# A change to a kernel

A Trainium2 kernel in Tile. Each change is traced through the code before it is run; then its result is given, and at the end why.

## The inputs

From the reference program:

~~~python
D_MODEL = 1024
BATCH = 1
SEQ = 1024
DEPTH = 1
HEAD_DIM = 64
D_MIX = D_MODEL
A_WIDTH = D_MIX // 4
A_HEADS = A_WIDTH // HEAD_DIM
B_WIDTH = D_MIX // 2
B_HEADS = B_WIDTH // HEAD_DIM
B_KV_HEADS = B_HEADS // 4
B_GROUP = B_HEADS // B_KV_HEADS
WINDOW = 128
C_WIDTH = D_MIX // 4
C_HEADS = C_WIDTH // HEAD_DIM
CHUNK = 64
D_FF = (11 * D_MODEL) // 4
CONV_WIDTH = 3
PLE_DIM = 256
ROPE_THETA = 10000.0
EPS = 1e-6
PART_SIZES = [A_WIDTH, A_WIDTH, A_WIDTH, A_WIDTH,
              B_WIDTH, B_KV_HEADS * HEAD_DIM, B_KV_HEADS * HEAD_DIM,
              C_WIDTH, C_WIDTH, C_WIDTH, C_WIDTH]
D_IN = int(sum(PART_SIZES))
SPLITS = [int(v) for v in np.cumsum(PART_SIZES)[:-1]]
kernel_name = "hybrid_hgrn2_swa_retention_trunk"
_drawn_inputs = setup_inputs
def setup_inputs(seed: int = 0) -> dict:
    key = jax.random.key(seed)
    ks = jax.random.split(key, 20)
    nrm = lambda k, shape, scale: jax.random.normal(k, shape, jnp.float32) * scale
    x = nrm(ks[0], (BATCH, SEQ, D_MODEL), 1.0)
    p = nrm(ks[1], (DEPTH, BATCH, SEQ, PLE_DIM), 1.0)
    offset = jax.random.randint(ks[2], (BATCH, 1), 0, 4096, dtype=jnp.int32)
    positions = (offset + jnp.arange(SEQ, dtype=jnp.int32)[None, :]).astype(jnp.int32)
    return {
        "x": x,
        "p": p,
        "positions": positions,
        "attn_norm": 1.0 + nrm(ks[3], (DEPTH, D_MODEL), 0.02),
        "w_in": nrm(ks[4], (DEPTH, D_MODEL, D_IN), D_MODEL ** -0.5),
        "hgrn_lb": nrm(ks[5], (DEPTH, A_WIDTH), 0.5),
        "hgrn_gnorm": 1.0 + nrm(ks[6], (DEPTH, A_WIDTH), 0.02),
        "attn_sinks": nrm(ks[7], (DEPTH, B_HEADS), 1.0),
        "w_out": nrm(ks[8], (DEPTH, D_MIX, D_MODEL), 0.5 * D_MIX ** -0.5),
        "ffn_norm": 1.0 + nrm(ks[9], (DEPTH, D_MODEL), 0.02),
        "w_gate": nrm(ks[10], (DEPTH, D_MODEL, D_FF), D_MODEL ** -0.5),
        "w_up": nrm(ks[11], (DEPTH, D_MODEL, D_FF), D_MODEL ** -0.5),
        "conv_w": nrm(ks[12], (DEPTH, CONV_WIDTH, D_FF), CONV_WIDTH ** -0.5),
        "conv_b": nrm(ks[13], (DEPTH, D_FF), 0.02),
        "w_down": nrm(ks[14], (DEPTH, D_FF, D_MODEL), 0.5 * D_FF ** -0.5),
        "ple_norm": 1.0 + nrm(ks[15], (DEPTH, D_MODEL), 0.02),
        "w_ple_gate": nrm(ks[16], (DEPTH, D_MODEL, D_MODEL), D_MODEL ** -0.5),
        "w_ple_proj": nrm(ks[17], (DEPTH, PLE_DIM, D_MODEL), 0.5 * PLE_DIM ** -0.5),
        "final_norm": 1.0 + nrm(ks[18], (D_MODEL,), 0.02),
    }
def setup_inputs(seed=0):
    import zlib
    import numpy as np
    out = dict(_drawn_inputs(seed))
    spreads = {}
    factors = {'attn_norm': 6.364,
     'hgrn_gnorm': 8.0,
     'attn_sinks': 200.0,
     'ffn_norm': 6.621,
     'conv_b': 21.901,
     'ple_norm': 200.0,
     'final_norm': 24.334,
     'p': 3.026,
     'w_ple_gate': 4.531,
     'w_ple_proj': 3.029}
    for name, (base, spread) in spreads.items():
        noise = np.random.default_rng([zlib.crc32(name.encode()), seed]).standard_normal(out[name].shape)
        drawn = base * np.exp(spread * noise) if base else spread * noise
        out[name] = __import__('jax').numpy.asarray(drawn.astype(out[name].dtype))
    for name, factor in factors.items():
        out[name] = (out[name] * factor).astype(out[name].dtype)
    return out
~~~

## The kernel

This version passes the check below. Parts that the changes do not touch are left out, as marked.

~~~python
import functools
from contextlib import ExitStack
import numpy as np
import concourse.bass as bass
import concourse.tile as tile
from concourse import mybir
from concourse._compat import with_exitstack
F32 = mybir.dt.float32
F32R = mybir.dt.float32r
I32 = mybir.dt.int32
U8 = mybir.dt.uint8
AF = mybir.ActivationFunctionType
ALU = mybir.AluOpType
AX = mybir.AxisListType
PSUM = bass.MemoryType.PSUM
P = 128
T = 1024
D = 1024
KD = D // P
NC = T // P
NF = 22
EPS = 1e-6
# ... lines 23 to 30 stand in the diff
LATE = ("bq1", "bq2", "bq3", "cg0", "cg1")
C_G1, C_G2, C_G3, C_G4 = 0, 8, 16, 24
C_CW, C_CB, C_GN, C_LB = 32, 32 + 66, 32 + 88, 32 + 90
N_SM = 32 + 92
TWO_PI = 2.0 * np.pi
def _parts():
    parts, rest = [], TWO_PI
    for _ in range(3):
        m, e = np.frexp(rest)
        p = np.ldexp(np.round(m * 256.0), int(e) - 8)
        parts.append(float(p))
        rest -= p
    parts.append(float(np.float32(rest)))
    return parts
PI_PARTS = _parts()
MAGIC = float(1.5 * 2**23)
PI_IN = float(np.nextafter(np.float32(np.pi), np.float32(0)))
DBG = []
@with_exitstack
def trunk(ctx: ExitStack, tc: tile.TileContext, a, out, dbg):
    nc = tc.nc
    V, S, G, TE = nc.vector, nc.scalar, nc.gpsimd, nc.tensor
    cp = ctx.enter_context(tc.tile_pool(name="const", bufs=1))
    big = ctx.enter_context(tc.tile_pool(name="big", bufs=16))
    wp = ctx.enter_context(tc.tile_pool(name="wp", bufs=2))
# ... lines 56 to 59 left out
    def pg(name):
        return ps.tile([P, H2], F32, tag="g", bufs=3, name=name)
    def b1(name):
        return ps.tile([P, H2], F32, tag="b1", bufs=5, name=name)
    def half(h):
        return slice(h * H2, (h + 1) * H2)
    def chunk(c):
        return slice(c * P, (c + 1) * P)
    def split_w(raw, shape, name, e=V):
        hi = wp.tile(shape, F32R, tag="whi", bufs=2, name=f"wh_{name}")
        S.copy(hi, raw)
        lo = wp.tile(shape, F32R, tag="wlo", bufs=2, name=f"wl_{name}")
        e.tensor_tensor(out=lo, in0=raw, in1=hi.bitcast(F32), op=ALU.subtract)
        return hi, lo
    def load_w(src, nk, name, n=P, e=V):
        with tc.high_priority(offset=3000):
            raw = wp.tile([P, nk, n], F32, tag="wraw", bufs=1, name=f"wr_{name}")
            nc.sync.dma_start(raw, src)
            return split_w(raw, [P, nk, n], name, e)
    def mm3(o, wh, wl, xh, xl, first, last, on=False):
        TE.matmul(o, wh, xh, start=first, stop=False, skip_group_check=on)
        TE.matmul(o, wh, xl, start=False, stop=False, skip_group_check=on)
        TE.matmul(o, wl, xh, start=False, stop=last, skip_group_check=on)
    ident = cp.tile([P, P], F32, name="ident")
    small = cp.tile([P, N_SM], F32, name="small")
    ones = cp.tile([P, 2], F32, name="ones")
    rs1 = cp.tile([P, T], F32, tag="rs", bufs=1, name="rs1")
    G.memset(ones, 1.0)
    def col(i):
        return small[:, i:i + 1]
    def rsqrt(y, v, n, pool):
        h = pool.tile([P, n], F32, tag="rq_h", bufs=2, name="rq_h")
        t = pool.tile([P, n], F32, tag="rq_t", bufs=2, name="rq_t")
        V.tensor_scalar(out=t.bitcast(I32), in0=v.bitcast(I32), scalar1=1, scalar2=None,
                        op0=ALU.logical_shift_right)
        V.tensor_scalar(out=y.bitcast(I32), in0=t.bitcast(I32), scalar1=-1.0, scalar2=float(0x5F3759DF),
                        op0=ALU.mult, op1=ALU.add)
        V.tensor_scalar(out=h, in0=v, scalar1=-0.5, scalar2=None, op0=ALU.mult)
        for _ in range(3):
            V.tensor_tensor(out=t, in0=y, in1=y, op=ALU.mult)
            V.tensor_tensor(out=t, in0=t, in1=h, op=ALU.mult)
            V.scalar_tensor_tensor(out=y, in0=t, scalar=1.5, in1=y, op0=ALU.add, op1=ALU.mult)
    def rms_sum(acc, cols, name, rest=None):
        n = (cols.stop - cols.start) // P
        pt = b1(f"ss_{name}")
        for c in range(n):
            ac = slice(cols.start + c * P, cols.start + (c + 1) * P)
# ... lines 107 to 109 left out
        v = cp.tile([P, 8], F32, tag="rb_v", bufs=2, name=f"rb_v{name}")
        y = cp.tile([P, 8], F32, tag="rb_y", bufs=2, name=f"rb_y{name}")
        V.tensor_scalar(out=v[:, :n], in0=pt[:, :n], scalar1=1.0 / D, scalar2=EPS, op0=ALU.mult, op1=ALU.add)
        rsqrt(y[:, :n], v[:, :n], n, cp)
        return y[:, :n]
    def rms_spread(y, name):
        pb = b1(f"rb_{name}")
# ... lines 117 to 120 left out
    def rms_bc(acc, rs, cols, name, rest=None):
        y = rms_sum(acc, cols, name, rest)
        n = y.shape[-1]
        for c0 in range(0, n, 4):
            m = min(4, n - c0)
            pb = rms_spread(y[:, c0:c0 + m], name)
            if rs is None:
                return pb
            S.copy(rs[:, cols.start + c0 * P:cols.start + (c0 + m) * P], pb)
# ... lines 130 to 140 left out
    xh, xl = [], []
    acc = ap.tile([P, T], F32, tag="zq", bufs=2, name="acc1")
    first = [[(pg if n * 2 + h < 3 else b1)(f"z_{FT[n]}{h}") for h in range(2)] for n in range(NS)]
    S.copy(ones[:, 1:2], ones[:, 0:1])
    idle = ap.tile([P, H2], F32, tag="st", bufs=2, name="idle")
    V.memset(idle, 0.0)
    pt = b1("idle")
# ... lines 148 to 150 left out
    with tc.high_priority(offset=100000):
        xs = [ap.tile([P, T], F32, tag="zg", bufs=4, name=f"x{k}") for k in range(4)]
        xs += [ap.tile([P, T], F32, tag=t, bufs=1, name=f"x{4 + k}") for k, t in enumerate(("ob", "zo"))]
        both = ap.tile([P, 2, T], F32, tag="ob2", bufs=1, name="x67")
        xs += [both[:, k, :] for k in range(2)]
        for k in range(KD):
            x = xs[k]
            hi = big.tile([P, T], F32R, tag="big", name=f"xh{k}")
            lo = big.tile([P, T], F32R, tag="big", name=f"xl{k}")
            if k % 2 == 0:
                raw = ap.tile([P, 2, NS * P], F32, tag=("s0", "s1", "kt", "zt")[k // 2], bufs=1, name=f"wr_s{k}")
                nc.sync.dma_start(raw, a["w_first"][k // 2])
            for h in range(2):
                nc.sync.dma_start(x[:, half(h)], a["xT"][k][:, half(h)])
            if k % 2 == 0:
                wh, wl = split_w(raw, [P, 2, NS * P], f"s{k}")
            for h in range(2):
                S.mul(hi[:, half(h)], x[:, half(h)], col(C_G1 + k))
                V.scalar_tensor_tensor(out=lo[:, half(h)], in0=x[:, half(h)], scalar=col(C_G1 + k),
                                       in1=hi[:, half(h)].bitcast(F32), op0=ALU.mult, op1=ALU.subtract)
            if k == 0:
                S.square(acc, x)
            else:
                sq = ap.tile([P, T], F32, tag="zv", bufs=2, name=f"sq{k}")
                S.square(sq, x)
                V.tensor_tensor(out=acc, in0=acc, in1=sq, op=ALU.add)
            xh.append(hi)
            xl.append(lo)
            for n in range(NS):
                for h in range(2):
                    w = slice(n * P, n * P + P)
                    mm3(first[n][h], wh[:, k % 2, w], wl[:, k % 2, w], hi[:, half(h)], lo[:, half(h)],
                        k == 0, k == KD - 1)
# ... lines 184 to 188 left out
    G.tensor_copy(lmask, lm32)
    S.dma_start(sink, a["sinks"].to_broadcast([P, 8]))
    V.tensor_scalar(out=nsink, in0=sink, scalar1=-1.0, scalar2=None, op0=ALU.mult)
    def project(name, post):
        wh, wl = load_w(a["w_in"][FT.index(name) - NS], KD, name, e=G if name in LATE else V)
        os = [pg(f"z_{name}{h}") for h in range(2)]
        steps = [(h, k) for h in range(2) for k in range(KD)]
        if name == FT[-1]:
            steps = [(h, k) for k in range(KD) for h in range(2)]
        for n, (h, k) in enumerate(steps):
            mm3(os[h], wh[:, k, :], wl[:, k, :], xh[k][:, half(h)], xl[k][:, half(h)], k == 0, k == KD - 1)
            if n % 4 == 3 and n < 2 * KD - 1:
                yield 2.6
        post(os)
        yield 2.6
    def mixed_in(work, fill, ratio, lead=0.0):
# ... lines 205 to 217 left out
        for _ in fill:
            pass
# ... lines 220 to 222 left out
    def zt(name, tag, bufs):
        return ap.tile([P, T], F32, tag=tag, bufs=bufs, name=name)
# ... lines 225 to 228 left out
    def transposed(src, name, evac):
        for h in range(2):
            pt = b1(f"{name}{h}")
            for c in range(4):
                TE.transpose(pt[:, chunk(c)], src[:, chunk(h * 4 + c)], ident)
            evac(h, pt.rearrange("p (c d) -> p c d", c=4))
    def token_major(src, name, tag, bufs):
        t = ap.tile([P, NC, P], F32, tag=tag, bufs=bufs, name=name)
        transposed(src, "t" + name, lambda h, pt: S.copy(t[:, h * 4:h * 4 + 4, :], pt))
# ... lines 238 to 244 left out
    def head_out(po, dst):
        pv = po.rearrange("p (c d) -> p c d", c=NC)
        sq = ap.tile([P, NC, 64], F32, tag="kt", bufs=1, name="hsq")
        S.square(sq, pv)
        v = ap.tile([P, NC], F32, tag="hv", bufs=2, name="hv")
        y = ap.tile([P, NC], F32, tag="hy", bufs=2, name="hy")
        V.tensor_reduce(out=v, in_=sq, axis=AX.X, op=ALU.add)
        V.tensor_scalar(out=v, in0=v, scalar1=1.0 / 64, scalar2=EPS, op0=ALU.mult, op1=ALU.add)
        rsqrt(y, v, NC, ap)
        V.tensor_tensor(out=dst.rearrange("p c (e d) -> p (c e) d", e=2), in0=pv,
                        in1=y[:, :, None].to_broadcast([P, NC, 64]), op=ALU.mult)
    def states(kt, vt, decay, name):
        st = ap.tile([P, NC, 2, 64], F32, tag="st", bufs=2, name=f"st{name}")
        for hd in range(2):
            G.memset(st[hd * 64:hd * 64 + 64, :, 1 - hd, :], 0.0)
        yield st
        for c0 in (0, 4):
            n = min(4, NC - 1 - c0)
            pu = b1(f"u{name}")
            for c in range(n):
                TE.matmul(pu[:, chunk(c)], kt[:, c0 + c, :], vt[:, c0 + c, :], start=True, stop=True)
            for c in range(c0, c0 + n):
                for hd in range(2):
                    r = slice(hd * 64, hd * 64 + 64)
# ... lines 269 to 271 left out
                    else:
                        V.scalar_tensor_tensor(out=st[r, c + 1, hd, :], in0=st[r, c, hd, :], scalar=decay(hd, c),
                                               in1=u, op0=ALU.mult, op1=ALU.add)
            yield 0.9
    def mixed(zo, sT, kt, vt, q, decay, name):
        steps = states(kt, vt, decay, name)
        st = next(steps)
        yield from steps
        for h in range(2):
            po = b1(f"po{name}{h}")
            for c in range(h * 4, h * 4 + 4):
# ... lines 283 to 285 left out
                for hd in range(2):
                    r = slice(hd * 64, hd * 64 + 64)
# ... lines 288 to 290 left out
    def split(src, gain, name, e=V, parts=1):
        hi, lo = [big.tile([P, T], F32R, tag="big", name=x + name) for x in "hl"]
        for i in range(parts):
            c = slice(i * T // parts, (i + 1) * T // parts)
            if gain is None:
                S.copy(hi[:, c], src[:, c])
                e.tensor_tensor(out=lo[:, c], in0=src[:, c], in1=hi[:, c].bitcast(F32), op=ALU.subtract)
            else:
                S.mul(hi[:, c], src[:, c], gain)
                V.scalar_tensor_tensor(out=lo[:, c], in0=src[:, c], scalar=gain, in1=hi[:, c].bitcast(F32),
                                       op0=ALU.mult, op1=ALU.subtract)
        return hi, lo
# ... lines 303 to 314 left out
    V.tensor_tensor(out=lbt, in0=small[:, C_LB:C_LB + 2], in1=small[:, C_LB:C_LB + 2], op=ALU.subtract)
    S.activation(lbt, lbt, AF.Exp)
    V.reciprocal(oml, lbt)
    V.tensor_tensor(out=lbt, in0=lbt, in1=oml, op=ALU.mult)
    V.tensor_tensor(out=lbt, in0=lbt, in1=lbt, op=ALU.subtract)
    V.tensor_scalar(out=oml, in0=lbt, scalar1=-1.0, scalar2=1.0, op0=ALU.mult, op1=ALU.add)
    def hgrn_f(j, of):
# ... lines 322 to 324 left out
        S.activation(k, f, AF.Sigmoid, scale=-1.0)
        S.activation(f, f, AF.Sigmoid)
        V.tensor_scalar(out=k, in0=k, scalar1=oml[:, j:j + 1], scalar2=None, op0=ALU.mult)
        V.tensor_scalar(out=f, in0=f, scalar1=oml[:, j:j + 1], scalar2=lbt[:, j:j + 1], op0=ALU.mult, op1=ALU.add)
        return f, k
    def hgrn_q(j, o):
        q = ap.tile([P, 2, 2, H2], F32, tag=("qs", "ob2")[j], bufs=1, name=f"q{j}")
        for hd in range(2):
            r = slice(hd * 64, hd * 64 + 64)
            G.memset(q[r, :, 1 - hd, :], 0.0)
        for h in range(2):
            for hd in range(2):
                r = slice(hd * 64, hd * 64 + 64)
                V.tensor_tensor(out=q[r, h, hd, :], in0=o[h][r], in1=rs1[r, half(h)], op=ALU.mult)
        return q
    def hgrn(j, zo, f, q, k, v):
# ... lines 341 to 344 left out
        def diagonal(h):
            for hd in range(2):
                r = slice(hd * 64, hd * 64 + 64)
                pt = b1(f"l{j}d{h}{hd}")
# ... lines 349 to 354 left out
        def level(n, h):
            m = LEVELS[n]
            keys = 64 if m == 64 else P
            pt = b1(f"l{j}{n}{h}")
# ... lines 359 to 370 left out
        for h in range(2):
            diagonal(h)
            qv = q[:, h, :, :]
            V.tensor_tensor(out=qv, in0=qv, in1=f[:, None, half(h)].to_broadcast([P, 2, H2]), op=ALU.mult)
            yield 1.75
        fm, off = f, 0
        for n, m in enumerate(LEVELS):
            nb = H2 // (2 * m)
# ... lines 379 to 395 left out
        for hd in range(2):
            r = slice(hd * 64, hd * 64 + 64)
            S.copy(qp[r].rearrange("p (h t) -> p h t", h=2), q[r, :, hd, :])
        yield from mixed(zo, sT, kt, vt, qp, lambda hd, c: fm[hd * 64:hd * 64 + 64, c:c + 1], f"a{j}")
    cosT = ap.tile([P, T], F32, name="cosT")
    sinT = ap.tile([P, T], F32, name="sinT")
    def rope_tables():
# ... lines 403 to 405 left out
        S.dma_start(pi.bitcast(I32), a["pos"].to_broadcast([P, T]))
        V.tensor_copy(ang, pi.bitcast(I32))
        yield
        V.tensor_scalar(out=ang, in0=ang, scalar1=rope[:, 0:1], scalar2=None, op0=ALU.mult)
        V.tensor_scalar(out=n, in0=ang, scalar1=float(1.0 / TWO_PI), scalar2=MAGIC, op0=ALU.mult, op1=ALU.add)
        yield
        V.tensor_scalar(out=n, in0=n, scalar1=MAGIC, scalar2=None, op0=ALU.subtract)
        for c in PI_PARTS:
            V.scalar_tensor_tensor(out=ang, in0=n, scalar=-c, in1=ang, op0=ALU.mult, op1=ALU.add)
            yield
        V.tensor_scalar(out=ang, in0=ang, scalar1=PI_IN, scalar2=-PI_IN, op0=ALU.min, op1=ALU.max)
        S.activation(sinT, ang, AF.Sin, scale=rope[:, 1:2])
        yield
        S.activation(n, ang, AF.Abs)
        V.tensor_scalar(out=n, in0=n, scalar1=-1.0, scalar2=float(np.pi / 2), op0=ALU.mult, op1=ALU.add)
# ... lines 421 to 424 left out
    def beside(work, side):
# ... lines 426 to 429 left out
        for _ in side:
            pass
    def roped(o, name, tag, bufs):
# ... lines 433 to 439 left out
        (G if name in LATE else V).tensor_tensor(out=t, in0=t, in1=sinT, op=ALU.mult)
        V.tensor_tensor(out=z, in0=z, in1=t, op=ALU.add)
        return z
    def retention(j, zo, k, q, v):
# ... lines 444 to 449 left out
        for h in range(2):
            for hd in range(2):
                r = slice(hd * 64, hd * 64 + 64)
                pt = b1(f"sc{j}{h}{hd}")
# ... lines 454 to 461 left out
        V.tensor_tensor(out=qv, in0=qv, in1=qdec[:, j:j + 1, :].to_broadcast([P, NC, P]), op=ALU.mult)
# ... lines 463 to 467 left out
    def window(k, vt, heads):
        ks2, kl2 = k
        vd = ap.tile([P, NC, P], F32, tag="kt", bufs=1, name="vd")
        V.tensor_tensor(out=vd[:, :NC - 1, :], in0=vt[:, :NC - 1, :], in1=vt[:, 1:, :], op=ALU.subtract)
        todo = [(i, hd, n0) for i in range(4) for hd in range(2) for n0 in range(0, NC, 2)]
        live = {}
        def first(i, hd, n0):
# ... lines 475 to 481 left out
            pt = b1(f"sb{i}{hd}{n0}")
# ... lines 483 to 485 left out
            for n in (n0, n0 + 1):
                ks = slice((n - 1) * P, (n + 1) * P) if n else slice(0, P)
# ... lines 488 to 490 left out
            u0 = 0 if n0 else 1
            if not n0:
                V.tensor_tensor(out=sm[:, 0, :], in0=sm[:, 0, :], in1=wmask, op=ALU.add)
            V.copy_predicated(sm[:, u0:, :], lmask[:, 0:1, :].to_broadcast([P, 2 - u0, P]), pv[:, u0:, 0, :])
# ... lines 495 to 503 left out
        def second(i, hd, n0, pr):
            tp = b1(f"tb{i}{hd}{n0}")
# ... lines 506 to 512 left out
        def third(i, hd, n0, pT):
            r = slice(hd * 64, hd * 64 + 64)
            if n0 == 0:
                live["po"] = b1(f"pob{i}{hd}")
# ... lines 517 to 523 left out
            if n0 == NC - 2:
# ... lines 525 to 528 left out
                V.tensor_tensor(out=den, in0=den, in1=es, op=ALU.add)
# ... lines 530 to 533 left out
        for x in range(len(todo) + 2):
            if x < len(todo):
                prs[x] = first(*todo[x])
# ... lines 537 to 542 left out
    def window_out(i, zo):
        hi = big.tile([P, T], F32R, tag="big", name=f"hmb{i}")
        lo = big.tile([P, T], F32R, tag="big", name=f"lmb{i}")
        def evac(h, pt):
            pt = pt.rearrange("p c d -> p (c d)")
            S.copy(hi[:, half(h)], pt)
            V.tensor_tensor(out=lo[:, half(h)], in0=pt, in1=hi[:, half(h)].bitcast(F32), op=ALU.subtract)
        transposed(zo.rearrange("p c d -> p (c d)"), f"mb{i}", evac)
        dump(f"mixb{i}", hi)
        return hi, lo
    with tc.high_priority(offset=100000):
        rms_bc(acc, rs1, slice(0, T), "x")
    got = {}
    def keep(name, fn):
        def post(o):
            got[name] = fn(o)
# ... lines 559 to 573 left out
    def mix_tile(name, z, gate, gain):
        mix[name] = gated(z, got[gate], gain, name)
        yield 0.9
    v = plain(first[2], "ai0", "zt", 1)
    f, k = hgrn_f(0, first[0])
    q = hgrn_q(0, first[1])
# ... lines 580 to 583 left out
    f, k = got["af1"]
    za = z
    z = out_tile("oa1")
    mixed_in(hgrn(1, z, f, got["aq1"], k, got["ai1"]),
# ... lines 588 to 590 left out
    mixed_in(retention(0, zc[0], got["ck0"], got["cq0"], got["cv0"]),
             tiles_of(rot("ck1", "zk"), mix_tile("a1", z, "ag1", gain(1)), rot("cq1", "zq"), value("cv1")), 1, 5.0)
    mixed_in(retention(1, zc[1], got["ck1"], got["cq1"], got["cv1"]),
             tiles_of(rot("bk", "zk"), value("bv"), rot("bq0", "zq")), 1)
    vb = token_major(got["bv"], "vb", "zv", 2)
    kl2 = [ap.tile([P, T], F32R, tag="st", bufs=2, name=f"kl{hd}") for hd in range(2)]
    ks2 = [ap.tile([P, T], F32R, tag=f"s{hd}", bufs=1, name=f"kh{hd}") for hd in range(2)]
    for hd in range(2):
        r = slice(hd * 64, hd * 64 + 64)
        for x in (0, 64):
            S.copy(ks2[hd][x:x + 64], got["bk"][r])
        for x in (0, 64):
            V.tensor_tensor(out=kl2[hd][x:x + 64], in0=got["bk"][r], in1=ks2[hd][r].bitcast(F32), op=ALU.subtract)
    zb = [None] * 4
    def heads(i):
        q = []
        qs = ap.tile([P, 2, T], F32R, tag="qs", bufs=1, name=f"qs{i}")
        for hd in range(2):
            r = slice(hd * 64, hd * 64 + 64)
            o = slice(64 - hd * 64, P - hd * 64)
            t = qs[:, hd, :]
            S.copy(t[r], got[f"bq{i}"][r])
            V.tensor_tensor(out=t[o], in0=got[f"bq{i}"][r], in1=t[r].bitcast(F32), op=ALU.subtract)
            q.append(t)
        if i == 1:
            both = ap.tile([P, 2, NC, P], F32, tag="ob2", bufs=1, name="ob12")
            zb[1:3] = [both[:, x, :, :] for x in range(2)]
        elif i != 2:
            zb[i] = ap.tile([P, NC, P], F32, tag="zt" if i else "ob", bufs=1, name=f"ob{i}")
        return q, zb[i]
    mixed_in(window((ks2, kl2), vb, heads),
             tiles_of(rot("bq1", "zq"), rot("bq2", "zq"), rot("bq3", "zq"), gates("cg0"), gates("cg1")), 0.82, 8.0)
    mh = [split(mix[n], None, n, G) for n in ("a0", "a1")]
    mh += [window_out(i, zb[i]) for i in range(4)]
    mh += [split(gated(zc[j], got[f"cg{j}"], None, f"c{j}"), None, f"c{j}") for j in range(2)]
# ... lines 626 to 632 stand in the diff
        if tag in ("wraw", "whi", "wlo"):
            return wp.tile(list(shape), dt, tag=tag, bufs=1 if tag == "wraw" else 2, name=name)
        return fp.tile(list(shape), dt, tag=tag, bufs=BUFS[tag], name=name)
    def two(tile_):
        return tile_.rearrange("p (a t) -> p a t", a=2)
    def hl(hi, lo, src, e=V):
        S.copy(hi, src)
        e.tensor_tensor(out=lo, in0=src, in1=hi.bitcast(F32), op=ALU.subtract)
    def sum_squares(acc, src, first, cols=slice(0, T), tag="us", e=G):
        if first:
            S.square(acc[:, cols], src[:, cols])
        else:
            sq = f4(tag, "sq2")
            S.square(sq[:, cols], src[:, cols])
# ... lines 647 to 653 stand in the diff
    pT = []
    wpp = []
    def load_raw(src, name, n):
        with tc.high_priority(offset=3000):
            raw = f4("wraw" if n < 3 else ("w4", "w5", "wraw")[n % 3], f"wr_{name}", (P, KD, P))
            nc.sync.dma_start(raw, src)
            return split_w(raw, [P, KD, P], name)
    def out_tile_half(d, h):
        wh, wl = load_raw(a["w_out"][d], f"wo{d}{h}", 8 * h + d)
        c = half(h)
        nc.sync.dma_start(r[d][:, c], a["xT"][d][:, c])
        o = pg(f"o{d}{h}")
        for k in range(KD):
            mm3(o, wh[:, k, :], wl[:, k, :], mh[k][0][:, c], mh[k][1][:, c], k == 0, k == KD - 1)
        V.tensor_tensor(out=r[d][:, c], in0=o, in1=r[d][:, c], op=ALU.add)
        G.dma_start(r_dram[d][:, c], r[d][:, c])
        sum_squares(acc2, r[d], d == 0, c, tag="ws", e=G if d < KD - 2 else V)
    def norm(d, h, rs):
        c = half(h)
        V.scalar_tensor_tensor(out=r[d][:, c], in0=r[d][:, c], scalar=col(C_G2 + d), in1=rs, op0=ALU.mult, op1=ALU.mult)
    def first_halves(rs):
        for j in range(4):
            t = f4("hx", f"b1{j}", (P, 2, 2, H2), F32R)
            for i in range(2):
                norm(j + 4 * i, 0, rs)
                hl(t[:, 0, i, :], t[:, 1, i, :], r[j + 4 * i][:, half(0)])
                B[1 + i][j] = (t[:, 0, i, :], t[:, 1, i, :])
    def load_p():
        for h in range(2):
            raw = f4(("gs", "cv")[h], f"p{h}", (P, 2, H2))
            nc.sync.dma_start(raw, a["pT"][:, :, half(h)])
            t = f4("hx", f"pT{h}", (P, 2, 2, H2), F32R)
            hl(t[:, 0], t[:, 1], raw)
            pT.append(t)
    for d in range(KD):
        out_tile_half(d, 0)
    for d in range(KD):
# ... lines 691 to 699 left out
    for n, (h, i, d) in enumerate((h, i, d) for h in range(2) for i in range(2) for d in range(4)):
        hi, lo = wpp[i]
        o = pg(f"pp{n}")
        for k in range(2):
            mm3(o, hi[:, d, k, :], lo[:, d, k, :], pT[h][:, 0, k, :], pT[h][:, 1, k, :], k == 0, k == 1)
        if d % 2 == 0:
            st = f4(("gs", "cv", "us")[n // 2 % 3], f"pst{n}", (P, 2, H2))
        S.copy(st[:, d % 2, :], o)
        if d % 2:
            G.dma_start(pp_dram[h][i * 4 + d - 1:i * 4 + d + 1].rearrange("d p t -> p d t"), st)
        if n == 1:
            with tc.high_priority(offset=100):
                y = rms_sum(acc2, half(1), "r1")
        if n == 3:
            with tc.high_priority(offset=5):
                rs2 = rms_spread(y, "r1")
    def form(n, j, src, tag):
        t = f4(tag, f"b{n}{j}", (P, 2, H2), F32R)
        hl(t[:, 0], t[:, 1], src)
        B[n][j] = (t[:, 0], t[:, 1])
    def minus(out, x, y):
        V.tensor_tensor(out=out, in0=x, in1=y, op=ALU.subtract)
    def weights_up_1(f):
        g = f4("ws" if f == 2 else "w5" if f > 2 and f % 2 else "wraw", f"wg{f}")
        nc.sync.dma_start(g.rearrange("p (k c) -> p k c", k=KD), a["w_gu"][f, 0])
        hi, lo = [f4(t, f"{t}g{f}", dt=F32R) for t in ("whi", "wlo")]
        hl(hi, lo, g)
        return g, {n + 1: (hi[:, half(n)], lo[:, half(n)]) for n in range(2)}
    def weights_up_2(f, g, A):
        u = f4("ws", f"wu{f}")
        nc.sync.dma_start(u.rearrange("p (k c) -> p k c", k=KD), a["w_gu"][f, 1])
        def put(src, ns, hi, lo):
# ... lines 732 to 749 stand in the diff
            self.bank = {}
        def prod(self, n):
            to = {2: "a", 5: "d", 3: "d"}.get(n, "b")
            first = to not in self.bank
            if first:
                self.bank[to] = (pg if to == "a" else b1)(f"g{to}{self.f}")
            wh, wl = [x.rearrange("p (k c) -> p k c", k=4) for x in self.A[n]]
            for k in range(4):
                xh, xl = B[n][k]
                mm3(self.bank[to], wh[:, k, :], wl[:, k, :], xh, xl, first and k == 0, k == 3, not first)
        def early(self):
            self.prod(1)
            self.prod(2)
        def rest(self):
            f, bank = self.f, self.bank
            gs, cv, us = [f4(t, f"{t}{f}") for t in ("gs", "cv", "us")]
            g0, g1 = [gs[:, half(i)] for i in range(2)]
            u0, u1 = [us[:, half(i)] for i in range(2)]
            def w(j):
                return col(C_CW + 3 * f + j)
            def copy(out, to):
                S.copy(out, bank[to])
            def plus(out, to):
                V.tensor_tensor(out=out, in0=bank[to], in1=out, op=ALU.add)
            def conv():
                S.activation(cv, gs, AF.Identity, bias=col(C_CB + f), scale=w(2))
                V.scalar_tensor_tensor(out=cv[:, 1:], in0=gs[:, :T - 1], scalar=w(1), in1=cv[:, 1:],
                                       op0=ALU.mult, op1=ALU.add)
                V.scalar_tensor_tensor(out=cv[:, 2:], in0=gs[:, :T - 2], scalar=w(0), in1=cv[:, 2:],
                                       op0=ALU.mult, op1=ALU.add)
                S.activation(cv, cv, AF.Gelu_apprx_tanh)
# ... lines 781 to 783 left out
            if f == 0:
                self.prod(5)
                copy(u1, "d")
# ... lines 787 to 792 left out
                plus(u1, "b")
            else:
                if f > 2:
                    s1 = fp.tile([P, H2], F32, tag="s1", bufs=1, name=f"s1{f}")
                    self.prod(1)
                    copy(s1, "b")
                    self.prod(5)
                    copy(u1, "d")
                self.prod(6)
                copy(g1, "b")
                if f > 2:
                    self.prod(2)
                    V.tensor_tensor(out=g0, in0=bank["a"], in1=s1, op=ALU.add)
                else:
                    self.prod(5)
                    copy(u1, "d")
                self.prod(7)
                plus(u1, "b")
                self.prod(3)
                plus(g1, "d")
                conv()
# ... lines 814 to 820 stand in the diff
        raw, A0 = weights_up_1(0)
        weights_up_2(0, raw, A0)
    for j in range(4):
        norm(j, 1, rs2)
        minus(lft[j], rgt[j], lft[j])
        form(5, j, lft[j], "big")
    with tc.high_priority(offset=3000):
        raw, A1 = weights_up_1(1)
        raw2, A2 = weights_up_1(2)
    for j in range(4):
        norm(j + 4, 1, rs2)
        form(3, j, rgt[j + 4], "big")
    for j in range(4):
        minus(lft[j], rgt[j + 4], lft[j])
        form(6, j, lft[j], "big")
    for j in range(4):
        minus(rgt[j], rgt[j + 4], rgt[j])
        form(7, j, rgt[j], "big")
    for j in range(4):
        minus(lft[j + 4], lft[j + 4], lft[j])
        form(4, j, lft[j + 4], "r")
    units = [Unit(0, A0), Unit(1, A1), Unit(2, A2)]
    for x in units:
        x.early()
    weights_up_2(1, raw, A1)
    units[0].rest()
    units[1].rest()
    with tc.high_priority(offset=150):
        weights_up_2(2, raw2, A2)
    units[2].rest()
    for f in range(3, NF):
# ... lines 852 to 948 stand in the diff
        c = slice(t0, t1)
        w = t1 - t0
        ogs, pts = [], []
        def gate_in(d):
            t = f4("big", f"pt{d}{n}")[:, :w]
            V.tensor_tensor(out=t, in0=ogs[d], in1=rs3[:, c], op=ALU.mult)
            S.activation(t, t, AF.Sigmoid)
            V.tensor_tensor(out=t, in0=pts[d // 2][:, d % 2, :], in1=t, op=ALU.mult)
            V.tensor_tensor(out=r[d][:, c], in0=r[d][:, c], in1=t, op=ALU.add)
            if d < KD - 1:
                sum_squares(acc4[0], r[d], d == 0, c, "ws", V)
            else:
                V.tensor_tensor(out=t, in0=r[d][:, c], in1=r[d][:, c], op=ALU.mult)
                last_sq.append(t)
            S.mul(r[d][:, c], r[d][:, c], col(C_G4 + d))
        for d in range(KD):
            if d % 2 == 0:
                with tc.high_priority(offset=200):
                    t = f4("hx", f"ppt{d}{n}", (P, 2, w))
                    h = t0 // H2
                    G.dma_start(t, pp_dram[h][d:d + 2, :, t0 - h * H2:t1 - h * H2].rearrange("d p t -> p d t"))
                    pts.append(t)
            g0, g1 = wpg[d]
            og = pg(f"pg{d}{n}")[:, :w]
            for k in range(KD):
# ... lines 974 to 981 stand in the diff
                gate_in(d - 1)
        gate_in(KD - 1)
    def finish(n, t0, t1):
        c = slice(t0, t1)
        w = t1 - t0
        pb = rms_bc(acc4[0][:, c], None, slice(0, w), f"f{n}", last_sq[n])
        for d in range(0, KD, 2):
            V.tensor_tensor(out=r2[d // 2][:, :, c], in0=r2[d // 2][:, :, c],
                            in1=pb[:, None, :].to_broadcast([P, 2, w]), op=ALU.mult)
            nc.sync.dma_start(out[d:d + 2, :, c].rearrange("d p t -> p d t"), r2[d // 2][:, :, c])
    last_sq = []
    before = None
    for n, (t0, t1) in enumerate(PIECES):
        embed(n, t0, t1, before)
        before = functools.partial(finish, n, t0, t1)
    before()
INV_FREQ = [float.fromhex(s) for s in (
# ... lines 999 to 1003 left out
def constants():
# ... lines 1005 to 1007 left out
    for n, m in enumerate(LEVELS):
# ... lines 1009 to 1027 left out
def columns():
    base = dict(aq=0, af=256, ai=512, ag=768, bq=1024, bk=1536, bv=1664, cq=1792, ck=2048, cv=2304, cg=2560)
# ... lines 1030 to 1043 left out
def tiles(w):
    k, n = w.shape
    return w.reshape(k // P, P, n // P, P).transpose(2, 1, 0, 3)
def pairs(w):
    k, n = w.shape
    return w.reshape(k // (2 * P), 2, P, n).transpose(0, 2, 1, 3)
def cols(v):
    return v.reshape(-1, P).T
def layout(x, p, positions, attn_norm, w_in, hgrn_lb, hgrn_gnorm, attn_sinks, w_out, ffn_norm, w_gate, w_up, conv_w,
           conv_b, w_down, ple_norm, w_ple_gate, w_ple_proj, final_norm):
    cw = conv_w[0].reshape(3, NF, P).transpose(2, 1, 0).reshape(P, 3 * NF)
    a = {
        "xT": x[0].T.reshape(KD, P, T),
        "pT": p[0, 0].T.reshape(2, P, T).transpose(1, 0, 2),
        "pos": positions.reshape(1, T),
        "w_in": tiles(w_in[0][:, columns()])[NS:],
        "w_first": pairs(w_in[0][:, columns()[:NS * P]]),
        "w_out": tiles(w_out[0][mix_rows()]),
        "w_gu": np.stack([tiles(w_gate[0]), tiles(w_up[0])], 1),
        "w_pg": tiles(w_ple_gate[0]),
        "w_pp": tiles(w_ple_proj[0]).reshape(2, 4, P, 2, P).transpose(0, 2, 1, 3, 4).reshape(2, P, 8, P),
        "sinks": attn_sinks.reshape(1, 8),
# ... lines 1066 to 1075 stand in the diff
    import concourse.bacc as _bacc
    from concourse.bass_utils import run_bass_kernel_spmd as _run
    nc = _bacc.Bacc("TRN2", target_bir_lowering=False, num_devices=1)
    arrays = layout(**{n: np.asarray(v) for n, v in inputs.items()})
    aps = {n: nc.dram_tensor(n, v.shape, mybir.dt.from_np(v.dtype), kind="ExternalInput").ap()
           for n, v in arrays.items()}
    out = nc.dram_tensor("out", (KD, P, T), F32, kind="ExternalOutput").ap()
    dbg = {n: nc.dram_tensor("dbg_" + n, s, F32, kind="ExternalOutput").ap() for n, s in DBG}
    with tile.TileContext(nc) as tc:
        trunk(tc, aps, out, dbg)
    r = _run(nc, [arrays], core_ids=[0])
    y = r.results[0]["out"]
    return np.ascontiguousarray(y.reshape(D, T).T).reshape(1, T, D)
~~~

## The check

Each version is built for the chip and then run in the instruction-level simulator with its race detector on. The run must end, and the outputs must be finite and agree with the reference within bounds. A version can fail by a data race, a semaphore race, a deadlock, NaN or inf, wrong values, a read of memory that it has not written, or a refusal by the build. The simulator fills memory that was never written with NaN and refuses most reads of bytes that still belong to an earlier tile. Tile gives a tile its slot at its first write; tiles of one tag take their slots in the order in which the code first writes them, while other ready work may be reordered; a deadlock over slots is found when the kernel is built.

## Change 1, to the kernel above

~~~diff
--- before.py
+++ after.py
@@ -23,8 +23,8 @@
 H2 = 512
 LEVELS = (1, 2, 4, 8, 16, 32, 64)
 PIECES = ((0, 512), (512, 768), (768, 1024))
-NR, NE = 12, 3
-NK = NF - NR - NE
+NJ = NF // 2
+DOWN = (1, 2, 6, 5, 7, 3, 4)
 FT = ["af0", "aq0", "ai0", "af1", "aq1", "ai1", "ag0", "ck0", "cq0", "cv0", "ag1", "ck1", "cq1", "cv1",
       "bk", "bv", "bq0", "bq1", "bq2", "bq3", "cg0", "cg1"]
 NS = 3
@@ -626,7 +626,7 @@
     att.__exit__(None, None, None)
     fp = ctx.enter_context(tc.tile_pool(name="ffn", bufs=1))
     dp = ctx.enter_context(tc.tile_pool(name="spill", bufs=1, space=bass.MemoryType.DRAM))
-    BUFS = {"hx": 6, "r": 8, "gs": 1, "cv": 1, "us": 1, "w4": 1, "w5": 1, "ws": 4}
+    BUFS = {"hx": 6, "r": 8, "gs": 1, "cv": 1, "us": 2, "w4": 1, "w5": 1, "ws": 3}
     def f4(tag, name, shape=(P, T), dt=F32):
         if tag == "big":
             return big.tile(list(shape), dt, tag="big", name=name)
@@ -647,7 +647,11 @@
             e.tensor_tensor(out=acc[:, cols], in0=acc[:, cols], in1=sq[:, cols], op=ALU.add)
     r_dram = [dp.tile([P, T], F32, name=f"rd{d}") for d in range(KD)]
     pp_dram = [dp.tile([KD, P, H2], F32, name=f"ppd{h}") for h in range(2)]
-    h3_dram = [dp.tile([P, T], F32, name=f"h3d{f}") for f in range(NF)]
+    he_dram = [dp.tile([P, H2], F32, name=f"hed{j}") for j in range(NJ)]
+    ho_dram = [dp.tile([P, T], F32, name=f"hod{j}") for j in range(NJ)]
+    ta_dram = [dp.tile([P, T], F32, name=f"tad{j}") for j in range(NJ)]
+    tb_dram = [dp.tile([P, T], F32, name=f"tbd{j}") for j in range(NJ)]
+    s_dram = [dp.tile([4, P, H2], F32, name=f"sd{j}") for j in range(NJ)]
     B = {n: [None] * 4 for n in range(1, 8)}
     acc2 = f4("ws", "acc2")
     r = [f4("r", f"r{d}") for d in range(KD)]
@@ -732,18 +736,16 @@
             hl(hi, lo, src)
             for i, n in enumerate(ns):
                 A[n] = (hi[:, half(i)], lo[:, half(i)])
-        s = f4("ws", f"s13{f}")
+        s = f4("ws", f"s12{f}")
         V.tensor_tensor(out=s[:, half(0)], in0=u[:, half(0)], in1=u[:, half(1)], op=ALU.add)
-        minus(s[:, half(1)], g[:, half(0)], u[:, half(0)])
-        z = f4("ws", f"s24{f}")
-        minus(z[:, half(0)], s[:, half(0)], g[:, half(0)])
-        minus(z[:, half(1)], g[:, half(1)], z[:, half(0)])
-        t = f4("hx", f"f13{f}", (P, 2, T), F32R)
-        put(s, (5, 7), t[:, 0], t[:, 1])
-        put(z, (6, 3), *[f4(t, f"{c}f24{f}", dt=F32R) for c, t in zip("hl", ("r", "r") if f else ("ws", "w5"))])
+        minus(u[:, half(0)], g[:, half(0)], u[:, half(0)])
+        minus(s[:, half(1)], s[:, half(0)], g[:, half(0)])
+        t = f4("hx", f"f12{f}", (P, 2, T), F32R)
+        put(s, (5, 6), t[:, 0], t[:, 1])
+        minus(g[:, half(1)], g[:, half(1)], s[:, half(1)])
+        put(u, (7, 4), *[f4(t, f"{c}f34{f}", dt=F32R) for c, t in zip("hl", ("r", "r") if f else ("us", "w5"))])
         t = f4("w4", f"f4{f}", dt=F32R)
-        hl(t[:, half(0)], t[:, half(1)], u[:, half(1)])
-        A[4] = (t[:, half(0)], t[:, half(1)])
+        put(g[:, half(1)], (3,), t[:, half(0)], t[:, half(1)])
     class Unit:
         def __init__(self, f, A):
             self.f, self.A = f, A
@@ -814,7 +816,31 @@
             self.prod(4)
             V.tensor_tensor(out=u0, in0=bank["b"], in1=cv[:, half(0)], op=ALU.mult)
             V.tensor_tensor(out=u1, in0=u1, in1=cv[:, half(1)], op=ALU.mult)
-            G.dma_start(h3_dram[f], us)
+            j = f // 2
+            if f % 2 == 0:
+                G.dma_start(he_dram[j], u1)
+                even.append(us)
+                return
+            G.dma_start(ho_dram[j], us)
+            e0, e1 = [even[j][:, half(i)] for i in range(2)]
+            t1, t2 = [cv[:, half(i)] for i in range(2)]
+            minus(t1, e0, e1)
+            minus(t2, u0, t1)
+            G.dma_start(ta_dram[j], cv)
+            minus(e0, u0, e0)
+            minus(e1, u1, t2)
+            G.dma_start(tb_dram[j], even[j])
+    def sums_down(n):
+        j, c = n // 2, slice(n % 2 * 256, n % 2 * 256 + 256)
+        t = cp.tile([P, 4, 256], F32, tag="rs", bufs=1, name=f"sd{n}")
+        G.dma_start(t, a["w_dn"][j][:, :, c].rearrange("b p c -> p b c"))
+        a11, a12, a21, a22 = [t[:, i, :] for i in range(4)]
+        V.tensor_tensor(out=a22, in0=a21, in1=a22, op=ALU.add)
+        minus(a21, a11, a21)
+        minus(a11, a22, a11)
+        minus(a12, a12, a11)
+        G.dma_start(s_dram[j][:, :, c].rearrange("b p c -> p b c"), t)
+    even = []
     lft = [t[:, half(0)] for t in r]
     rgt = [t[:, half(1)] for t in r]
     with tc.high_priority(offset=3000):
@@ -852,97 +878,97 @@
         with tc.high_priority(offset=3000):
             raw, A = weights_up_1(f)
             weights_up_2(f, raw, A)
+        sums_down(f - 3)
         Unit(f, A).rest()
-    def h3_parts(f, again, hi, lo):
-        with tc.high_priority(offset=600 if again else 250):
-            raw = f4("ws", f"h3r{f}{again}")
-            (G if again else nc.sync).dma_start(raw, h3_dram[f])
-            hl(hi, lo, raw)
-        return hi, lo
-    def weights_down(src, n, name):
-        with tc.high_priority(offset=400):
-            raw, hi, lo = [f4(t, f"wd{name}{t}", (P, n, P), dt)
-                           for t, dt in (("wraw", F32), ("whi", F32R), ("wlo", F32R))]
-            nc.sync.dma_start(raw, src)
-            hl(hi, lo, raw)
-        return hi, lo
-    def down(o, w, i, x, h, first, last):
-        mm3(o, w[0][:, i, :], w[1][:, i, :], x[0][:, half(h)], x[1][:, half(h)], first, last)
-    def streamed(f, again):
-        return h3_parts(f, again, *[f4("r", f"{c}3{f}{again}", dt=F32R) for c in "hl"])
-    def kept(f):
-        if f == NF - 1 or f == NF - 2:
-            t = f4("hx", f"h3{f}", (P, 2, T), F32R)
-            return h3_parts(f, 0, t[:, 0], t[:, 1])
-        return h3_parts(f, 0, *[f4("big", f"{c}3{f}", dt=F32R) for c in "hl"])
-    def banks(p):
-        return [[(pg if d * 2 + h < 3 else b1)(f"d{p}{d}{h}") for h in range(2)] for d in range(4)]
+    for n in range(NF - 3, NF):
+        sums_down(n)
+    steps = [(i, j) for i in DOWN for j in range(NJ)]
+    raws = {}
+    def operands(i, j):
+        w = a["w_dn"][j]
+        x = {1: w[0], 2: w[1], 4: w[3], 6: s_dram[j][0], 3: s_dram[j][1], 7: s_dram[j][2], 5: s_dram[j][3]}[i]
+        y = {1: he_dram[j], 2: ho_dram[j][:, half(1)], 3: ho_dram[j][:, half(0)], 5: ta_dram[j][:, half(0)],
+             6: ta_dram[j][:, half(1)], 7: tb_dram[j][:, half(0)], 4: tb_dram[j][:, half(1)]}[i]
+        return x, y
+    def parts(g):
+        with tc.high_priority(offset=300):
+            if g % 2 == 0:
+                raws[g // 2] = f4("hx", f"hr{g}", (P, 4, H2))
+                for x in range(4 * (g // 2), min(len(steps), 4 * (g // 2) + 4)):
+                    nc.sync.dma_start(raws[g // 2][:, x % 4, :], operands(*steps[x])[1])
+            n = min(2, len(steps) - 2 * g)
+            rw = f4("ws" if g % 2 else "wraw", f"wdr{g}", (P, 2, H2))
+            for x in range(n):
+                nc.sync.dma_start(rw[:, x, :], operands(*steps[2 * g + x])[0])
+            got = []
+            for raw, tags in ((rw, ("whi", "wlo")), (raws[g // 2][:, g % 2 * 2:g % 2 * 2 + 2, :], ("big", "big"))):
+                hi, lo = [f4(t, f"{c}{t}d{g}", (P, 2, H2), F32R) for c, t in zip("hl", tags)]
+                hl(hi[:, :n], lo[:, :n], raw[:, :n])
+                got.append((hi, lo))
+        return got
     r = [None] * KD
     r2 = []
+    gs3 = {}
     acc3 = []
-    gs3 = {}
+    TAGS3 = [("r", "r")] * 4 + [("gs", "cv"), ("us", "us"), ("w4", "w5"), ("big", "big")]
     def residual(i):
         t = f4("hx", f"rr{i}", (P, 2, T))
         for d in (2 * i, 2 * i + 1):
             r[d] = t[:, d % 2, :]
             nc.sync.dma_start(r[d], r_dram[d])
         r2.append(t)
-    def add_in(d, os):
-        for h in range(2):
-            V.tensor_tensor(out=r[d][:, half(h)], in0=os[h], in1=r[d][:, half(h)], op=ALU.add)
-        if d == 0:
+    def done(d, h):
+        c = half(h)
+        if not acc3:
             acc3.append(f4("ws", "acc3"))
-        sum_squares(acc3[0], r[d], d == 0, tag="ws", e=G if d < KD - 2 else V)
-    def split3(d, tags):
-        hi, lo = [f4(t, f"{c}p{d}", dt=F32R) for t, c in zip(tags, "hl")]
-        for c in [half(0), half(1)] if d == KD - 1 else [slice(0, T)]:
-            S.mul(hi[:, c], r[d][:, c], col(C_G3 + d))
-            V.scalar_tensor_tensor(out=lo[:, c], in0=r[d][:, c], scalar=col(C_G3 + d), in1=hi[:, c].bitcast(F32),
-                                   op0=ALU.mult, op1=ALU.subtract)
-        gs3[d] = (hi, lo)
+        sum_squares(acc3[0], r[d], d == (0 if h else 4), c, tag="ws", e=V)
+        if d not in gs3:
+            gs3[d] = [f4(t, f"{c}p{d}", dt=F32R) for t, c in zip(TAGS3[d], "hl")]
+        hi, lo = gs3[d]
+        S.mul(hi[:, c], r[d][:, c], col(C_G3 + d))
+        V.scalar_tensor_tensor(out=lo[:, c], in0=r[d][:, c], scalar=col(C_G3 + d), in1=hi[:, c].bitcast(F32),
+                               op0=ALU.mult, op1=ALU.subtract)
     wpg = {}
     def gate_weights(d):
-        with tc.high_priority(offset=500):
-            raw = f4("ws" if d < 3 or d % 2 else "wraw", f"wpg{d}")
+        with tc.high_priority(offset=500 if d > 2 else 0):
+            raw = f4("us" if d < 3 else "ws" if d % 2 else "wraw", f"wpg{d}")
             nc.sync.dma_start(raw.rearrange("p (k c) -> p k c", k=KD), a["w_pg"][d])
             tags = ("whi", "wlo") if d in (3, 4) else ("big", "big")
             hi, lo = [f4(t, f"{c}pg{d}", dt=F32R) for t, c in zip(tags, "hl")]
             hl(hi, lo, raw)
             wpg[d] = [x.rearrange("p (k c) -> p k c", k=KD) for x in (hi, lo)]
-    os = banks(0)
-    h3 = {}
-    for f in range(NF):
-        x = streamed(f, 0) if f < NR else kept(f)
-        h3[f] = x
-        w = weights_down(a["w_dn0"][f], 4, f"a{f}")
-        if f == NF - 4:
-            for i in range(2):
-                residual(i)
+    TO = {1: (0, 1), 6: (0, 0), 7: (4, 0), 4: (4, 1), 2: (0, 1), 5: (4, 0), 3: (0, 0)}
+    DONE = {2: (0, 1), 7: (4, 0), 3: (0, 0), 4: (4, 1)}
+    got = {}
+    bank = {}
+    for n, (i, j) in enumerate(steps):
+        if n % 2 == 0:
+            got[n // 2] = parts(n // 2)
+        if n == 4:
+            for x in range(4):
+                residual(x)
+        (wh, wl), (xh, xl) = got[n // 2]
+        to = "y" if i in (2, 5, 3) else "x"
+        new = i in (1, 2, 5)
+        if new and j == 0:
+            bank[to] = [(pg if (d < 2 if to == "y" else d == 0) else b1)(f"d{i}{d}") for d in range(4)]
         for d in range(4):
-            for h in range(2):
-                down(os[d][h], w, d, x, h, f == 0, f == NF - 1)
-    for d in range(4):
-        add_in(d, os[d])
-    os = banks(1)
-    for n, f in enumerate([*range(NR, NR + NE), *range(NR)]):
-        x = streamed(f, 1) if f < NR else h3[f]
-        w = weights_down(a["w_dn1"][f], 4, f"b{f}")
-        for d in range(4):
-            for h in range(2):
-                down(os[d][h], w, d, x, h, n == 0, False)
-    for d in range(4):
-        split3(d, ("r", "r"))
-    for i in range(2, 4):
-        residual(i)
-    for d in range(4):
-        w = weights_down(a["w_dn2"][d], NK, f"c{d}")
-        for x in (d,) if d < 3 else range(3, KD):
-            gate_weights(x)
-        for h in range(2):
-            for i in range(NK):
-                down(os[d][h], w, i, h3[NR + NE + i], h, False, i == NK - 1)
-        add_in(4 + d, os[d])
-        split3(4 + d, (("gs", "cv"), ("us", "w4"), ("w5", "ws"), ("big", "big"))[d])
+            mm3(bank[to][d], wh[:, n % 2, d * P:d * P + P], wl[:, n % 2, d * P:d * P + P], xh[:, n % 2, :],
+                xl[:, n % 2, :], new and j == 0, j == NJ - 1, not new)
+        if j == NJ - 1:
+            d0, h = TO[i]
+            for d in range(4):
+                V.tensor_tensor(out=r[d0 + d][:, half(h)], in0=bank[to][d], in1=r[d0 + d][:, half(h)], op=ALU.add)
+            if i in DONE:
+                d0, h = DONE[i]
+                for d in range(4):
+                    done(d0 + d, h)
+            if i in (6, 5, 7):
+                gate_weights((6, 5, 7).index(i))
+            if i == 3:
+                pass
+    for d in range(3, KD):
+        gate_weights(d)
     rs3 = cp.tile([P, T], F32, tag="rs", bufs=1, name="rs3")
     acc4 = []
     def embed(n, t0, t1, before):
@@ -974,8 +1000,10 @@
                 mm3(og, g0[:, k, :], g1[:, k, :], gs3[k][0][:, c], gs3[k][1][:, c], k == 0, k == KD - 1)
             ogs.append(og)
             if n == 0 and d == 0:
-                rms_bc(acc3[0], rs3, slice(0, T), "p")
+                rms_bc(acc3[0], rs3, half(0), "p0")
                 acc4.append(f4("ws", "acc4"))
+            if n == 0 and d == 4:
+                rms_bc(acc3[0], rs3, half(1), "p1")
             if n and d == 1:
                 before()
             if d:
@@ -1066,10 +1094,7 @@
         "small": np.concatenate([cols(attn_norm[0]), cols(ffn_norm[0]), cols(ple_norm[0]), cols(final_norm), cw,
                                  cols(conv_b[0]), cols(hgrn_gnorm[0]), cols(hgrn_lb[0])], 1),
     }
-    wd = w_down[0].reshape(NF, P, KD, P)
-    for i in range(2):
-        a[f"w_dn{i}"] = wd[:NF - NK if i else NF, :, 4 * i:4 * i + 4, :]
-    a["w_dn2"] = wd[NF - NK:, :, 4:, :].transpose(2, 1, 0, 3)
+    a["w_dn"] = w_down[0].reshape(NJ, 2, P, 2, H2).transpose(0, 3, 1, 2, 4).reshape(NJ, 4, P, H2)
     a.update(constants())
     return {n: np.ascontiguousarray(v) for n, v in a.items()}
 def kernel(**inputs):
~~~

### Trace

1. The diff, hunk by hunk.
   - Constants: `NR, NE, NK` go; `NJ = 11` and the product order `DOWN = (1, 2, 6, 5, 7, 3, 4)` come.
   - `BUFS`: `us` goes from 1 to 2 slots, `ws` from 4 to 3.
   - DRAM: `h3_dram` is replaced by `he_dram`, `ho_dram`, `ta_dram`, `tb_dram`, `s_dram`.
   - `weights_up_2`: the weight sums are formed in place in `u` and `g`, and in `s`; tags `ws`, `hx`, `r`, `us`, `w5`, `w4`.
   - `Unit.rest`: even units keep `us` in `even`; odd units write differences. `sums_down` uses `cp` tag `rs`.
   - Down projection: 77 steps, `parts`, `residual`, `done`, `gate_weights`; tags `hx`, `ws`, `wraw`, `whi`, `wlo`, `big`, `r`, `us`, `gs`, `cv`, `w4`, `w5`; PSUM `x` and `y` bank sets.
   - `embed`: `rs3` is built as two halves. `layout`: one `w_dn`.

2. Does `weights_up_2` still give the same seven operands? The old code had S1 = u0+u1 for 5, S3 = g0-u0 for 7, S2 = S1-g0 for 6, S4 = g1-S2 for 3, and u1 for 4. The new `u` half 0 is g0-u0, `s` half 1 is S1-g0, `g` half 1 is g1-S2. `put(s, (5, 6))`, `put(u, (7, 4))` and `put(g[:, half(1)], (3,), ...)` match. In the last, `hi` is 512 wide, so `hi[:, half(0)]` is all of it. The in-place overwrite of `g` follows the splits that read it, as tile dependencies.

3. Is the down algebra right? `w_dn` index is 2*dhalf + parity, so w[0..3] = A11, A12, A21, A22. `sums_down` leaves S2, S4, S3, S1 in indices 0 to 3, and `operands` reads 6, 3, 7, 5 from those. With columns swapped (B11 = e1, B12 = e0, B21 = o1, B22 = o0), `t1` = e0-e1 is T1, `t2` = o0-t1 is T2, the new `e0` = o0-e0 is T3, and the new `e1` = o1-t2 is -T4. Destinations: (0,1) = P1+P2; (0,0) = (P1+P6)+(P5+P3); (4,0) = (P1+P6+P7)+P5; (4,1) = P1+P6+P7-A22*T4, with the sign in the stored -T4. These are the four Winograd results. `DONE` fires for (4,0) at 7, after 5, and for (0,0) at 3, after 6. The values are sound.

4. Do the PSUM banks fit? `x` takes 1 `g` and 3 `b1`; `y` takes 2 `g` and 2 `b1`; total 3 and 5, the tag limits. `y` for product 5 reopens after product 2 has been added into `r`. Products 6, 7, 4 and 3 run with `start` false onto banks nobody else writes, so the accumulate bits stay set, as the Trainium skill's PSUM page describes for a matmul without `first_mm`.

5. Are the loop ends covered? Steps 0 to 76 give g = 0 to 38. At g = 38, `n = min(2, 77 - 76) = 1`; only slot 0 of `raws[19]` and `rw` is written and `raw[:, :n]` reads only that. `sums_down` runs n = 0..18 in the loop, then 19, 20, 21: all 22 halves of the 11 `s_dram` tiles are written.

6. Does `hx` fit with six slots? First writes are `hr0`, `hr4`, then at n = 4 `rr0..rr3`; the four `rr` stay. The `hr` tiles alternate over the other two, each freed after its second `hl`. That closes.

7. `ws` with three slots in the up phase: `wg2`, `wu1` and `s121` are three; both of unit 1's go after its splits, so `wu2` and `s122` get slots. In the down phase `acc3`, `sq2` and an odd `rw` fit.

8. `us` with two slots in the up phase: `hf340` takes one, `us0` the other; `us1` takes the first once unit 0's products 7 and 4 have run. `us0` goes free after the `tb_dram` store in unit 1, before `us2` is needed. This holds through `us21`.

9. `us` in the down phase. The users are `gate_weights(d)` for d < 3, by `raw = f4("us" if d < 3 else ...)`, and `TAGS3[5] = ("us", "us")`. Calls in code order:
   - end of product 6: `gate_weights(0)` writes `wpg0` raw, freed after its `hl`;
   - end of product 5: `gate_weights(1)`, likewise freed;
   - end of product 7: `DONE[7] = (4, 0)` runs `done(4..7, 0)` first. `done(5, 0)` makes `gs3[5]` from two `us` tiles, first written by `S.mul` and `V.scalar_tensor_tensor`. Both slots are now taken;
   - still at product 7, `gate_weights((6, 5, 7).index(7))` is `gate_weights(2)`, whose raw is a third `us` tile.

10. Is either `gs3[5]` tile freed in time? `done(5, 1)` at product 4 writes the second half. The readers are `embed`: `mm3(og, g0[:, k, :], g1[:, k, :], gs3[k][0][:, c], ...)` over `k in range(KD)` for every d and every piece. The last read of `gs3[5]` is in the third piece, n = 2, d = 7.

11. Can `embed` get there without the waiting tile? `g0, g1 = wpg[d]`, and for n = 0, d = 2 those are the splits of the `wpg2` raw. They cannot be written before that raw is loaded, the load cannot have a slot before `gs3[5]` is released, and the release comes after all later pieces, which include d = 2 matmuls that need `wpg[2]`. The cycle is closed.

12. Could a reordering save it, with `wpg2` loaded before `gs3[5]`? Its context is `high_priority(offset=500 if d > 2 else 0)`, so it has no lift, and tiles of one tag are first written in code order: `done(5, 0)` stands before `gate_weights(2)`. A third slot does not exist: `"us": 2`. Putting `f4` on another path does not apply, as only `big` and the three weight tags are diverted.

13. The remaining places, briefly. `big` holds 6 from `wpg0..2` and 2 from `gs3[7]`, leaving room to rotate. `r` takes eight for `gs3[0..3]` once the unit operands are dead. `rms_bc` by halves covers `half(0)` and `half(1)` of `rs3`; the first piece reads only the first half, and `p1` is written at n = 0, d = 4, before piece 1.

14. Weighing: the arithmetic, bank use and loop ends hold. The one fault found is the third `us` tile behind two that live to the end of `embed`. It is independent of the schedule and of data, and arises while slots are being given, before any simulation. The forecast is a deadlock over slots found by the build.

Verdict before the run: it deadlocks (chance of passing: 4 in 100).

### Result

The version deadlocked.

~~~text
DeadlockException: Deadlock detected!
Tile hr32_8830 (needed by I-8831, InstDMACopy from kernel.py::898) is waiting for a slot of tag 'hx' of pool 'ffn' (bufs=6); all of that tag's slots are held by hr28_8680, hr30_8755, rr0_7610, rr1_7613, rr2_7616, rr3_7619.
Tile wdr32_8835 (needed by I-8836, InstDMACopy from kernel.py::902) is waiting for a slot of tag 'wraw' of pool 'wp' (bufs=1); all of that tag's slots are held by wdr30_8760.
Tile wpg2_8662 (needed by I-8663, InstDMACopy from kernel.py::935) is waiting for a slot of tag 'us' of pool 'ffn' (bufs=2); all of that tag's slots are held by hp5_8644, lp5_8645.
Tile hwhid30_8763 (needed by I-8765, InstTensorCopy from kernel.py::639) is waiting for a slot of tag 'whi' of pool 'wp' (bufs=2); all of that tag's slots are held by hwhid28_8688, hwhid29_8723.
If the tiles on a line above must be live at the same time, raise bufs= for their tag or give some of them another tag.
  line 1109, in kernel: with tile.TileContext(nc) as tc:
~~~

## Trying a fix

Steps 9 to 12 found this fault: `wpg2_8662` waits for tag `us` (bufs=2), held by `hp5_8644` and `lp5_8645`. The `hx`, `wraw` and `whi` waits follow it. Loading `gate_weights(2)` before `done(5, 0)` lets its raw tile come and go first, as `wpg0` and `wpg1` do.

~~~diff
--- before.py
+++ after.py
@@ -960,10 +960,10 @@
             for d in range(4):
                 V.tensor_tensor(out=r[d0 + d][:, half(h)], in0=bank[to][d], in1=r[d0 + d][:, half(h)], op=ALU.add)
+            if i in (6, 5, 7):
+                gate_weights((6, 5, 7).index(i))
             if i in DONE:
                 d0, h = DONE[i]
                 for d in range(4):
                     done(d0 + d, h)
-            if i in (6, 5, 7):
-                gate_weights((6, 5, 7).index(i))
             if i == 3:
                 pass
~~~

The raw `wpg2` now takes a `us` slot ahead of `gs3[5]` and frees it after its `hl`, which depends only on two `big` slots that rotate. `gs3[5]` then holds both slots with no later user. In `embed`, `big` keeps 14 tiles and two slots for `pt`, while `ws` needs `acc3`, `acc4` and `sq2`, exactly three. No count rises. The remaining risk is a numerical or slot fault in parts that no run has reached yet. Chance of passing: 87 in 100.

The patched version passed the check.

The run confirms that loading `gate_weights(2)` before `done(5, 0)` cures the deadlock, and with it the `hx`, `wraw` and `whi` waits; the patched version was not run on a chip. "depends only on two `big` slots that rotate" is false: the `hl` also needs the load of `wpg2`, and its splits keep their slots to the last piece. Of the products 6, 5 and 7, only 7 is also in `DONE`, so the patch changes only the place of `wpg2`'s load and split, which now stand ahead of `done`. Calling `gate_weights` after products 2, 6 and 5 would give the same order on `us`.

## Why change 1 failed

Tiles of one tag are first written in code order, so a temporary must not stand behind long-lived tiles that fill every slot of its tag when their last readers must wait for what is made from the temporary. The first half of this comes from the stated check, the second from the build's refusal. The original kernel drew these three raws from `ws`, and of the `gs3` tiles gave `us` only to the high part of `gs3[5]`.

On a chip. The build stops while the instructions are being ordered, so no program exists and nothing reaches a chip.

The trace in hindsight. Steps 9 to 12 decided it and hold. Step 6 is false in "First writes are `hr0`, `hr4`": `parts` fills `raws` at every even g, so the second is `hr2`, made at n = 4 before `residual`; the conclusion that two `hx` slots rotate stands. Step 11 closes the cycle through `embed`; the build already halted at the operands of product 3, likely through `big` order. The `ws` count of step 7 stands, since the patched version left `ws` as it was and passed. The trace named no second fault, and the run of the patched version showed none.

To carry over. When a tag's slots are given to tiles that live to the end of a later phase, list every first write of that tag in code order and check that, where they hold all the slots, no temporary of the same tag comes after them while the last readers of every one of those tiles depend on it.
